# A change to a kernel

A Trainium2 kernel in Tile for eight cores. Each change is traced through the code before it is run; then its result is given, and at the end why.

## The inputs

From the reference program:

~~~python
D_MODEL = 1024
BATCH = 1
SEQ = 1024
DEPTH = 2
HEAD_DIM = 64
DIFF_HEADS = D_MODEL // (4 * HEAD_DIM)
FOX_HEADS = D_MODEL // (2 * HEAD_DIM)
DIFF_QK = DIFF_HEADS * 2 * HEAD_DIM
DIFF_V = DIFF_HEADS * 2 * HEAD_DIM
FOX_QK = FOX_HEADS * HEAD_DIM
FOX_V = FOX_HEADS * HEAD_DIM
ATTN_IN_SPLIT = (DIFF_QK, DIFF_QK, DIFF_V, FOX_QK, FOX_QK, FOX_V, FOX_HEADS)
ATTN_IN_WIDTH = sum(ATTN_IN_SPLIT)
ATTN_OUT_WIDTH = DIFF_V + FOX_V
Q_BLOCK = 128
FORGET_BIAS_INIT = 3.0
RNN_BLOCK_W = 128
RNN_WIDTH = (4 * D_MODEL // 3) // RNN_BLOCK_W * RNN_BLOCK_W
RNN_BLOCKS = RNN_WIDTH // RNN_BLOCK_W
CONV_WIDTH = 4
RG_C = 8.0
D_FF = 4 * D_MODEL
PLE_DIM = 256
N_ATTN_LAYERS = (DEPTH + 1) // 2
N_REC_LAYERS = DEPTH // 2
NORM_EPS = 1e-6
SUBLN_EPS = 1e-5
kernel_name = "hybrid_diff_fox_rglru_block"
~~~

## The kernel

This version passes the check below. Parts that the changes do not touch are left out, as marked.

~~~python
import math
import numpy as np
import ml_dtypes
from concourse import mybir
import concourse.bass as bass
from concourse.libnrt import PhysicalAddress, get_dma_mask_from_physical, logical_to_physical_core_id
from concourse.kernels.custom_comms.operand import DstId, remote_transfer
BF = mybir.dt.bfloat16
F32 = mybir.dt.float32
ACT = mybir.ActivationFunctionType
ALU = mybir.AluOpType
AX = mybir.AxisListType
ET = mybir.EngineType
G8 = [list(range(8))]
NEG = -1.0e30
LAM0 = 0.8 - 0.6 * math.exp(0.0)
RING = 13
NENG = 8
def input_shard_spec():
    tok = ("core_a", "core_b", "hbm")
    return {"x": (None, tok, None), "p": (None, None, tok, None)}
def _phys(logical, node_id_4):
    return logical_to_physical_core_id(logical, node_id_4, trn_type="TRN2")
def _to_rank0(arm):
    rank = arm.logical % 8
    dst = _phys(arm.logical - rank, arm.node_id_4)
    free = get_dma_mask_from_physical(int(arm) % 128, dst)
    engines = [e for e in range(16) if free >> e & 1][:NENG]
    assert len(engines) == NENG, (arm, free)
    return rank, PhysicalAddress.from_phys(dst), sum(1 << e for e in engines)
# ... lines 31 to 47 left out
        sl = 2.0 ** (-8.0 * (r // 2 + 1) / 4)
# ... lines 49 to 58 left out
def kernel(tc, ins, outs):
    nc = tc.nc
    PS = bass.MemoryType.PSUM
# ... lines 62 to 68 left out
    with (
        tc.tile_pool(name="cst", bufs=1) as cst,
        tc.tile_pool(name="wst", bufs=RING) as wst,
        tc.tile_pool(name="psa", bufs=4, space=PS) as psa,
# ... lines 73 to 75 left out
def _body(tc, nc, ins, outs, cst, wst, psa, pid, t_cb, t_cf, t_pc, t_aug, t_sel):
    V_, S_, P_, T_ = nc.vector, nc.scalar, nc.gpsimd, nc.tensor
    dma = nc.sync.dma_start
    cnt = [0]
    def nm(s):
        cnt[0] += 1
        return f"{s}_{cnt[0]}"
    def pa(shape=(128, 512), dt=F32):
        return psa.tile(list(shape), dt, name=nm("pa"), tag="pa")
    def pb(dt=F32):
        return psb.tile([128, 1024], dt, name=nm("pb"), tag="pb")
    YS = [slice(0, 512), slice(512, 768), slice(768, 1024)]
    def ytiles():
        return [psf.tile([128, 512], F32, name=nm("y"), tag="y")[:, 0:sl.stop - sl.start] for sl in YS]
    def wtile(dt=BF):
        return wst.tile([128, 4096 if dt == BF else 2048], dt, name=nm("w"), tag="w")
    def load_rows(src, r0, nk):
        t = wtile()
        v = t[:, 0:nk * 1024].rearrange("p (k n) -> p k n", n=1024)
        s = src[r0:r0 + nk * 128, :].rearrange("(k p) n -> p k n", p=128)
        for k in range(nk):
            dma(out=v[:, k], in_=s[:, k])
        return v
    def load_cols(src, c0, n):
        t = wtile()
        v = t[:, 0:8 * n].rearrange("p (k n) -> p k n", n=n)
        s = src[:, c0:c0 + n].rearrange("(k p) n -> p k n", p=128)
        for k in range(0, 8, 2):
            dma(out=v[:, k:k + 2], in_=s[:, k:k + 2])
        return v
    def exchange(i, out, in_, **pat):
        inc = cc.remote_dma_broadcast_einops(out, in_, remote_sem=cc.sems[i], **pat)
        cc.wait_inc(cc.sems[i], inc, acquire=[out])
    gscr = cst.tile([128, 8], BF, name="gscr")
    gscr32 = cst.tile([128, 1], F32, name="gscr32")
    def gate_loads(i, src):
        dma(out=gscr[:, i:i + 1] if src.dtype == BF else gscr32[:], in_=src)
    sA = tc.tile_pool(name="sA", bufs=1)
    sa = sA.__enter__()
    evD = cst.tile([128, 8, 128], BF, name="evD")
    evF = cst.tile([128, 8, 64], BF, name="evF")
    evH = cst.tile([128, 8, 30], BF, name="evH")
    evC = cst.tile([128, 8, 20], F32, name="evC")
    xg = [sa.tile([128, 8, 256], BF, name=f"xg{j}") for j in range(4)]
    ccm = tc.collective(replica_groups=G8, shared_outs=[t[:] for t in xg] + [evD[:], evF[:], evH[:], evC[:]], sems=8)
    cc = ccm.__enter__()
    wqk = sa.tile([128, 8, 256], BF, name="wqk")
    wv = sa.tile([128, 8, 193], BF, name="wv")
    def wcols(c0):
        return ins["attn_w_in"][0, :, c0].rearrange("(k p) n -> p k n", p=128)
    xo = cst.tile([128, 1024], BF, name="xo")
    cb = cst.tile([128, 384], BF, name="cb")
    ident, mN, onesb = cb[:, 0:128], cb[:, 128:256], cb[:, 256:384]
    prow0 = sa.tile([8, 128], BF, name="prow0")
# ... lines 130 to 136 left out
    mineX = [sa.tile([128, 256], BF, name=f"mineX{j}") for j in range(4)]
    eps6 = cst.tile([128, 1], F32, name="eps6")
    V_.memset(eps6[:], 1e-6)
    tiny = cst.tile([128, 1], F32, name="tiny")
    V_.memset(tiny[:], 1e-30)
    mhalf = cst.tile([128, 8], F32, name="mhalf")
    V_.memset(mhalf[:], -0.5)
    zeros8 = cst.tile([128, 8], F32, name="zeros8")
    V_.memset(zeros8[:], 0.0)
    kc = sa.tile([128, 8, 70], BF, name="kc")
    qc = sa.tile([128, 8, 70], BF, name="qc")
    P_.memset(kc[:], 0.0)
    P_.memset(qc[:], 0.0)
    P_.memset(kc[:, :, 67:70], 1.0)
    P_.memset(qc[:, :, 64:67], 1.0)
    junk = sa.tile([128, 1024], BF, name="junk")
    ss = sa.tile([128, 1], F32, name="ss")
    rs = sa.tile([128, 1], F32, name="rs")
    V = sa.tile([128, 8, 193], BF, name="V")
    z18 = sa.tile([128, 18], F32, name="z18")
    g0 = sa.tile([128, 8], F32, name="g0")
    S_.activation(junk[:], xo[:], ACT.Square, scale=1.0 / 32, accum_out=ss[:])
    V_.tensor_scalar(rs[:], ss[:], 1e-6, None, op0=ALU.add)
    P_.tensor_tensor(rs[:], rs[:], mhalf[:, 0:1], ALU.pow)
# ... lines 161 to 163 left out
    rsh = sa.tile([128, 1], BF, name="rsh")
    rsl = sa.tile([128, 1], F32, name="rsl")
    dgh = sa.tile([128, 128], BF, name="dgh")
    dgl = sa.tile([128, 128], BF, name="dgl")
# ... lines 168 to 171 left out
    for j in range(4):
# ... lines 173 to 177 left out
        for i in range(2):
            k = 2 * j + i
            if j % 2 == 0:
                V_.tensor_scalar(mineX[j][:, i * 128:(i + 1) * 128], hp[:, i * 128:(i + 1) * 128], g0[:, k:k + 1], None, op0=ALU.mult)
            else:
                S_.mul(mineX[j][:, i * 128:(i + 1) * 128], hp[:, i * 128:(i + 1) * 128], g0[:, k:k + 1])
        exchange(j, xg[j][:], mineX[j][:], repeat="R p f -> S p R f")
    gate_loads(0, mineX[3][:, 0:1])
    dma(out=wv[:, :, 0:64], in_=wcols(bass.ds(pid * 64 + 2560, 64)))
    dma(out=wv[:, :, 64:65], in_=wcols(bass.ds(pid + 3072, 1)))
    dma(out=wv[:, :, 65:193], in_=wcols(bass.ds((pid // 2) * 128 + 1024, 128)))
    prow = sa.tile([128, 128], BF, name="prow")
# ... lines 190 to 195 left out
    bfg = sa.tile([128, 1], BF, name="bfg")
    dma(out=bfg[:], in_=ins["attn_b_forget"][0:1, bass.ds(pid, 1)].to_broadcast([128, 1]))
    cf = cst.tile([128, 384], F32, name="cf")
    dma(out=cf[:], in_=t_cf[:, :])
    tri32, ones32, id32 = cf[:, 0:128], cf[:, 128:256], cf[:, 256:384]
    qTd = sa.tile([70, 1024], BF, name="qTd")
    kTd = sa.tile([70, 1024], BF, name="kTd")
    qTf = sa.tile([70, 1024], BF, name="qTf")
    kTf = sa.tile([70, 1024], BF, name="kTf")
    dma(out=qTd[64:70, :], in_=t_aug[bass.ds(pid, 1), 0:6, :].rearrange("o r t -> (o r) t"))
    dma(out=kTd[64:70, :], in_=t_aug[bass.ds(pid, 1), 6:12, :].rearrange("o r t -> (o r) t"))
    lqk = cst.tile([128, 4, 64], BF, name="lqk")
# ... lines 208 to 213 left out
    pl = cst.tile([128, 2, 256], BF, name="pl")
    dma(out=pl[:], in_=ins["p"][:, 0, :, :].rearrange("l t c -> t l c"))
    gbc = cst.tile([128, 6, 1024], BF, name="gbc")
# ... lines 217 to 220 left out
    pcm = cst.tile([128, 20], F32, name="pcm")
    dma(out=pcm[:], in_=t_pc[bass.ds(pid, 1), :, :].rearrange("o p f -> (o p) f"))
    bias3 = cst.tile([128, 3, 128], BF, name="bias3")
# ... lines 224 to 226 left out
    sel = cst.tile([128, 10, 128], BF, name="sel")
# ... lines 228 to 247 left out
    def v_x(tb):
        ps = pa()
        for k in range(8):
            T_.matmul(ps[:, 0:193], xg[k // 2][:, tb, (k % 2) * 128:(k % 2 + 1) * 128], wv[:, k, :], start=(k == 0), stop=(k == 7))
        V_.tensor_copy(z18[:, tb:tb + 1], ps[:, 64:65])
        S_.copy(V[:, tb, :], ps[:, 0:193])
        P_.memset(V[:, tb, 64:65], 1.0)
    pcol = cst.tile([128, 128], F32, name="pcol")
    g_mix1 = pcol[:, 0:8]
    g_mlp = [pcol[:, 16:24], pcol[:, 24:32]]
    bf32 = sa.tile([128, 1], F32, name="bf32")
    e18 = sa.tile([128, 18], F32, name="e18")
    def pcol_prep():
        pp = pa((128, 128), BF)
        T_.transpose(pp[:], prow[:], ident)
        V_.tensor_copy(pcol[:], pp[:])
        V_.tensor_copy(bf32[:], bfg[:])
    def fox_prep0():
        V_.tensor_scalar(z18[:, 0:8], z18[:, 0:8], bf32[:], None, op0=ALU.add)
        V_.tensor_copy(z18[:, 8:18], pcol[:, 72:82])
        S_.activation(e18[:], z18[:], ACT.Abs)
        S_.activation(e18[:], e18[:], ACT.Exp, scale=-1.0)
        S_.activation(e18[:], e18[:], ACT.Ln, bias=1.0)
    lf = sa.tile([128, 18], F32, name="lf")
    ex = sa.tile([128, 8], F32, name="ex")
    cc32 = sa.tile([128, 8], F32, name="cc32")
    ls4 = cst.tile([128, 10], F32, name="ls4")
    def fox_prep1():
        V_.scalar_tensor_tensor(lf[:], z18[:], 0.0, e18[:], op0=ALU.min, op1=ALU.subtract)
        V_.tensor_scalar(ls4[:], lf[:, 8:18], 4.0, None, op0=ALU.mult)
        V_.memset(ex[:, 0:1], 0.0)
        V_.tensor_tensor_scan(ex[:, 1:8], lf[:, 0:7], zeros8[:, 0:7], 0.0, op0=ALU.add, op1=ALU.add)
        cps = pa((128, 8), F32)
        T_.matmul(cps[:], tri32, lf[:, 0:8], start=True, stop=False)
        T_.matmul(cps[:], ones32, ex[:], start=False, stop=True)
        return cps
    def fox_prep2(cps):
        V_.tensor_copy(cc32[:], cps[:])
        for i in range(3):
            V_.tensor_copy(qc[:, :, 67 + i], cc32[:])
            V_.tensor_scalar(kc[:, :, 64 + i], qc[:, :, 67 + i], -1.0, None, op0=ALU.mult)
            if i < 2:
                V_.tensor_tensor(cc32[:], cc32[:], qc[:, :, 67 + i], ALU.subtract)
    def fox_prep3(cols, dst):
        rp = pa((128, 1024), BF)
        for b in range(8):
            T_.transpose(rp[0:70, b * 128:(b + 1) * 128], cols[:, b, :], ident)
        S_.copy(dst[64:70, :], rp[64:70, :])
    mineD = cst.tile([128, 8, 128], BF, name="mineD")
    mineF = cst.tile([128, 8, 64], BF, name="mineF")
    db = cst.tile([128, 4, 128], BF, name="db")
    oT = cst.tile([128, 8, 128], BF, name="oT")
    sP = tc.tile_pool(name="sP", bufs=4)
    sp = sP.__enter__()
    psB = tc.tile_pool(name="psb", bufs=2, space=bass.MemoryType.PSUM)
    psb = psB.__enter__()
    blocks = [(0, i) for i in range(8)] + [(1, i) for i in range(7, -1, -1)]
    st = {}
    def a_nat(b):
        m, i = blocks[b]
        qT, kT = ((qTd, kTd), (qTf, kTf))[m]
        w = (i + 1) * 128
        q = qT[0:70, i * 128:(i + 1) * 128]
        sn = pb()
        for c in range(0, w, 512):
            e = min(c + 512, w)
            T_.matmul(sn[:, c:e], q, kT[0:70, c:e], start=True, stop=(e != w))
        T_.matmul(sn[:, w - 128:w], ident, mN, start=False, stop=True)
        nmx = sp.tile([128, 1], F32, name=nm("nmx"), tag="nmx")
        V_.tensor_reduce(nmx[:], sn[:, 0:w], axis=AX.X, op=ALU.max, negate=True)
        pN = sp.tile([128, 1024], BF, name=nm("pN"), tag="pN")
        S_.activation(pN[:, 0:w], sn[:, 0:w], ACT.Exp, bias=nmx[:])
        st[b] = (w, pN)
    def a_tr(b):
        w, pN = st[b]
        tT = pa((128, 1024), BF)
        for c in range(0, w, 128):
            T_.transpose(tT[:, c:c + 128], pN[:, c:c + 128], ident)
        pT = sp.tile([128, 1024], BF, name=nm("pT"), tag="pT", bufs=3)
        V_.tensor_copy(pT[:, 0:w], tT[:, 0:w])
        st[b] = (w, pT)
    def a_pv(b):
        m, i = blocks[b]
        w, pT = st.pop(b)
        c0, vw, sc, oc, mine = ((64, 129, 0, 1, mineD), (0, 65, 64, 0, mineF))[m]
        o = pa((128, 256), F32)
        for j in range(i + 1):
            T_.matmul(o[:, 0:vw], pT[:, j * 128:(j + 1) * 128], V[:, j, c0:c0 + vw], start=(j == 0), stop=(j == i))
        rc = sp.tile([128, 1], F32, name=nm("rc"), tag="rc")
        V_.reciprocal(rc[:], o[:, sc:sc + 1])
        S_.mul(mine[:, i, :], o[:, oc:oc + vw - 1], rc[:])
    nlam = cst.tile([128, 1], F32, name="nlam")
    sg8 = cst.tile([128, 1], F32, name="sg8")
    def lam_prep():
        lt = sa.tile([128, 64], F32, name="lt")
        lsum = sa.tile([128, 2], F32, name="lsum")
        for i in range(2):
            V_.tensor_tensor(lt[:], lqk[:, 2 * i, :], lqk[:, 2 * i + 1, :], ALU.mult)
            V_.tensor_reduce(lsum[:, i:i + 1], lt[:], axis=AX.X, op=ALU.add)
        S_.activation(lsum[:], lsum[:], ACT.Exp)
        V_.scalar_tensor_tensor(nlam[:], lsum[:, 1:2], -LAM0, lsum[:, 0:1], op0=ALU.add, op1=ALU.subtract)
        V_.tensor_scalar(sg8[:], pcol[:, 82:83], 1.0 - LAM0, None, op0=ALU.mult)
    d32 = sa.tile([128, 4, 128], F32, name="d32")
    dsq = sa.tile([128, 4, 128], F32, name="dsq")
    dss = sa.tile([128, 4], F32, name="dss")
    def combine1():
        evv = evD[:].rearrange("p (h m) f -> p h m f", m=2)
        V_.scalar_tensor_tensor(d32[:], evv[:, :, 1, :], nlam[:], evv[:, :, 0, :], op0=ALU.mult, op1=ALU.add)
        V_.tensor_tensor(dsq[:], d32[:], d32[:], ALU.mult)
        V_.tensor_reduce(dss[:], dsq[:], axis=AX.X, op=ALU.add)
        V_.tensor_scalar(dss[:], dss[:], 1.0 / 128, 1e-5, op0=ALU.mult, op1=ALU.add)
        P_.tensor_tensor(dss[:], dss[:], mhalf[:, 0:4], ALU.pow)
    def combine2():
        V_.tensor_tensor(db[:], d32[:], dss[:].unsqueeze(2).to_broadcast([128, 4, 128]), ALU.mult)
        tpd = pa((128, 512), BF)
        for k in range(4):
            T_.transpose(tpd[:, k * 128:(k + 1) * 128], db[:, k, :], ident)
        S_.mul(oT[:, 0:4, :], tpd[:].rearrange("p (k t) -> p k t", k=4), sg8[:])
    cps = None
    for s in range(19):
        if s < 16:
            a_nat(s)
        if s == 0:
# ... lines 371 to 375 left out
            a_tr(s - 2)
        if s >= 3:
            a_pv(s - 3)
        if s == 3:
            fox_prep0()
        if s == 4:
            cps = fox_prep1()
        if s == 5:
            fox_prep2(cps)
        if s == 6:
            fox_prep3(kc, kTf)
            fox_prep3(qc, qTf)
        if s == 9:
            lam_prep()
        if s == 10:
            exchange(4, evD[:], mineD[:], rearrange="R P S F -> S P R F")
        if s == 15:
            combine1()
        if s == 16:
            combine2()
    exchange(5, evF[:], mineF[:], rearrange="R P S F -> S P R F")
    psB.__exit__(None, None, None)
    psF = tc.tile_pool(name="psf", bufs=4, space=bass.MemoryType.PSUM)
    psf = psF.__enter__()
    sP.__exit__(None, None, None)
    sA.__exit__(None, None, None)
    sB = tc.tile_pool(name="sB", bufs=1)
    sb = sB.__enter__()
    m = ytiles()
    for y, sl in zip(m, YS):
        for k in range(4):
            T_.matmul(y, oT[:, k, :], wout[0][:, k, sl], start=(k == 0), stop=False)
    ehs = []
    def ple_proj(l):
        tp = pa((128, 256), BF)
        for k in range(2):
            T_.transpose(tp[:, k * 128:(k + 1) * 128], pl[:, l, k * 128:(k + 1) * 128], ident)
        pT2 = sb.tile([128, 256], BF, name=nm("plT"), tag="plT")
        V_.tensor_copy(pT2[:], tp[:])
        ej = sb.tile([128, 1024], BF, name=nm("ej"), tag="jk", bufs=2)
        es = sb.tile([128, 2], F32, name=nm("es"))
        er = cst.tile([128, 1024], BF, name=nm("er"))
        for hf in range(2):
            sl = slice(hf * 512, (hf + 1) * 512)
            ep = pa()
            for k in range(2):
                T_.matmul(ep[:], pT2[:, k * 128:(k + 1) * 128], wproj[:, l, k, sl], start=(k == 0), stop=(k == 1))
            S_.activation(ej[:, sl], ep[:], ACT.Square, scale=1.0 / 32, accum_out=es[:, hf:hf + 1])
            V_.tensor_tensor(er[:, sl], ep[:], gbc[:, l, sl], ALU.mult)
        r1 = sb.tile([128, 1], F32, name=nm("er1"))
        V_.scalar_tensor_tensor(r1[:], es[:, 0:1], eps6[:], es[:, 1:2], op0=ALU.add, op1=ALU.add)
        P_.tensor_tensor(r1[:], r1[:], mhalf[:, 0:1], ALU.pow)
        ehs.append((er, r1))
    def ple_scale(l):
        er, r1 = ehs[l]
        V_.tensor_scalar(er[:], er[:], r1[:], 0.5, op0=ALU.mult, op1=ALU.mult)
    ple_proj(0)
    tpf = pa((128, 512), BF)
    for k in range(4):
        T_.transpose(tpf[:, k * 128:(k + 1) * 128], evF[:, 2 * k:2 * k + 2, :].rearrange("p a b -> p (a b)"), ident)
    V_.tensor_copy(oT[:, 4:8, :], tpf[:].rearrange("p (k t) -> p k t", k=4))
    for y, sl in zip(m, YS):
        for k in range(4):
            T_.matmul(y, oT[:, 4 + k, :], wout[1][:, k, sl], start=False, stop=(k == 3))
    class H:
        pass
    def evac_T(hT, tp, q, gain):
        dst = hT[:, 2 * q:2 * q + 2, :]
        src = tp[:].rearrange("p (k t) -> p k t", k=2)
        if gain is None:
            if q % 2 == 0:
                V_.tensor_copy(dst, src)
            else:
                S_.copy(dst, src)
        elif q % 2 == 0:
            V_.tensor_tensor(dst, src, gain[:, 2 * q:2 * q + 2].unsqueeze(2).to_broadcast([128, 2, 128]), ALU.mult)
        else:
            for k in range(2):
                S_.mul(hT[:, 2 * q + k, :], tp[:, k * 128:(k + 1) * 128], gain[:, 2 * q + k:2 * q + k + 1])
    def tr_q(hb, q):
        tp = pa((128, 256), BF)
        for k in range(2):
            kk = 2 * q + k
            T_.transpose(tp[:, k * 128:(k + 1) * 128], hb[:, kk * 128:(kk + 1) * 128], ident)
        return tp
    def post_norm(y, g, h, hb, epst, gain, filler=None, keep=True):
        hp = [pa(), pa()]
        for k in range(8):
            T_.matmul(hp[k // 4][:, (k % 4) * 128:(k % 4 + 1) * 128], hb[:, k * 128:(k + 1) * 128], ident, start=(k % 4 == 0), stop=False)
        s3 = sb.tile([128, 3], F32, name=nm("s3"))
        r = sb.tile([128, 2], F32, name=nm("r"))
        jk = sb.tile([128, 1024], BF, name=nm("jk"), tag="jk", bufs=2)
        yg = sb.tile([128, 1024], BF, name=nm("yg"), tag="yg", bufs=2)
        for i, sl in enumerate(YS):
            S_.activation(jk[:, sl], y[i], ACT.Square, scale=1.0 / 32, accum_out=s3[:, i:i + 1])
        for i in range(2):
            V_.tensor_tensor(yg[:, YS[i]], y[i], g[:, YS[i]], ALU.mult)
        V_.scalar_tensor_tensor(r[:, 0:1], s3[:, 0:1], epst, s3[:, 1:2], op0=ALU.add, op1=ALU.add)
        V_.tensor_tensor(r[:, 1:2], r[:, 0:1], s3[:, 2:3], ALU.add)
        P_.tensor_tensor(r[:, 1:2], r[:, 1:2], mhalf[:, 0:1], ALU.pow)
        V_.tensor_tensor(yg[:, YS[2]], y[2], g[:, YS[2]], ALU.mult)
        dr = sb.tile([128, 128], BF, name=nm("dr"), tag="dr", bufs=2)
        V_.tensor_scalar(dr[:], ident, r[:, 1:2], None, op0=ALU.mult)
        if filler is not None:
            filler()
        hT = sb.tile([128, 8, 128], BF, name=nm("hT"), tag="hT", bufs=2)
        for k in range(8):
            T_.matmul(hp[k // 4][:, (k % 4) * 128:(k % 4 + 1) * 128], yg[:, k * 128:(k + 1) * 128], dr[:], start=False, stop=(k % 4 == 3))
        for i in range(2):
            src = hp[0][:, i * 256:(i + 1) * 256].rearrange("p (k t) -> p k t", k=2)
            if gain is None:
                V_.tensor_copy(hT[:, 2 * i:2 * i + 2, :], src)
            else:
                V_.tensor_tensor(hT[:, 2 * i:2 * i + 2, :], src, gain[:, 2 * i:2 * i + 2].unsqueeze(2).to_broadcast([128, 2, 128]), ALU.mult)
        if gain is None:
            for i in range(2):
                S_.copy(hT[:, 4 + 2 * i:6 + 2 * i, :], hp[1][:, i * 256:(i + 1) * 256].rearrange("p (k t) -> p k t", k=2))
        else:
            for k in range(4):
                S_.mul(hT[:, 4 + k, :], hp[1][:, k * 128:(k + 1) * 128], gain[:, 4 + k:5 + k])
        hn = sb.tile([128, 1024], F32, name=nm("h"), tag="h", bufs=2)
        V_.scalar_tensor_tensor(hn[:], yg[:], r[:, 1:2], h[:], op0=ALU.mult, op1=ALU.add)
        if not keep:
            return None, hT, hn
        hbn = sb.tile([128, 1024], BF, name=nm("hb"), tag="hb", bufs=2)
        S_.copy(hbn[:], hn[:])
        return hbn, hT, hn
    def meansq(hb):
        v = sb.tile([128, 1], F32, name=nm("v"))
        jk = sb.tile([128, 1024], BF, name=nm("jk"), tag="jk", bufs=2)
        S_.activation(jk[:], hb[:], ACT.Square, scale=1.0 / 32, accum_out=v[:])
        V_.tensor_scalar(v[:], v[:], 1e-6, None, op0=ALU.add)
        return v
    def mlp(hb, hT, l, side, gate=None):
        f = ytiles()
        epsv = sb.tile([128, 1], F32, name=nm("epsv"))
        acts = {}
        def down(c, i):
            a, wd = acts[c]
            for j in range(4):
                T_.matmul(f[i], a[:, j * 128:(j + 1) * 128], wd[:, j, YS[i]], start=(c == 0 and j == 0), stop=(c == 7 and j == 3))
        for c in range(8):
            wu = load_cols(ins["mlp_w_up"][l], c * 512, 512)
            if c == 0 and gate is not None:
                gate()
            wd = load_rows(ins["mlp_w_down"][l], c * 512, 4)
            a = sb.tile([128, 512], BF, name=nm("a"), tag="act", bufs=3)
            u = pa()
            for i in range(32):
                j, k = (i % 4, i // 4) if c == 0 else (i // 8, i % 8)
                T_.matmul(u[:, j * 128:(j + 1) * 128], wu[:, k, j * 128:(j + 1) * 128], hT[:, k, :], start=(i == 0), stop=(i == 31))
            r = sb.tile([128, 512], F32, name=nm("r"), tag="relu", bufs=2)
            S_.activation(r[:], u[:], ACT.Relu)
            V_.scalar_tensor_tensor(a[:], u[:], 0.0, r[:], op0=ALU.max, op1=ALU.mult)
            acts[c] = (a, wd)
            if c == 1:
                v = meansq(hb)
                V_.scalar_tensor_tensor(epsv[:], v[:], 1e-6, v[:], op0=ALU.mult, op1=ALU.mult)
            if 1 <= c <= 6:
                for i in range(3):
                    down(c - 1, i)
            side(c)
        for i in range(3):
            down(6, i)
            down(7, i)
        return f, epsv
    def ple(hT, he, l, nq, done, last=False):
        wg = [load_rows(ins["ple_w_gate"][l], 0, 4), load_rows(ins["ple_w_gate"][l], 512, 4)]
        t = sb.tile([128, 1024], F32, name=nm("t"), tag="t", bufs=1)
        ob = sb.tile([128, 1024], BF, name=nm("hb"), tag="hb", bufs=2)
        hn = sb.tile([128, 1024], F32, name=nm("h"), tag="h", bufs=2)
        W = 1024 // nq
        for q in range(nq):
            sl = slice(q * W, (q + 1) * W)
            z = pa((128, W), F32)
            for k in range(8):
                T_.matmul(z[:], hT[:, k, :], wg[k // 4][:, k % 4, sl], start=(k == 0), stop=(k == 7))
            S_.activation(t[:, sl], z[:], ACT.Tanh, scale=0.5)
            V_.tensor_tensor(t[:, sl], t[:, sl], ehs[l][0][:, sl], ALU.mult)
            V_.tensor_tensor(ob[:, sl], t[:, sl], he[:, sl], ALU.add)
            done(q, sl, ob)
        if last:
            return None, None
        V_.tensor_tensor(hn[:], t[:], he[:], ALU.add)
        return ob, hn
    h1b, h1T, h1 = post_norm(m, gbc[:, 2, :], xo, xo, eps6[:], g_mlp[0], filler=lambda: ple_proj(1))
    diagw = wtile()[:].rearrange("p (i t) -> p i t", t=128)
    diagw2 = sb.tile([128, 8, 128], BF, name="diagw2")
    def dgw(i):
        return diagw[:, i, :] if i < 32 else diagw2[:, i - 32, :]
    def side0(c):
        if c == 0:
            ple_scale(0)
            ple_scale(1)
        for i in range(c * 5, c * 5 + 5):
            V_.tensor_scalar(dgw(i), ident, pcol[:, 32 + i:33 + i], None, op0=ALU.mult)
    def add_e(h, l):
        he = sb.tile([128, 1024], F32, name=nm("he"), tag="he", bufs=1)
        V_.tensor_tensor(he[:], h[:], ehs[l][0][:], ALU.add)
        return he
    hes = {}
    def side0b(c):
        side0(c)
        if c == 2:
            hes[0] = add_e(h1, 0)
    f0, ev0 = mlp(h1b, h1T, 0, side0b)
    _, h2T, he0 = post_norm(f0, gbc[:, 3, :], hes[0], h1b, ev0[:], None, keep=False)
    hT3 = sb.tile([128, 8, 128], BF, name="hT3", tag="hT", bufs=2)
    v4 = sb.tile([128, 4], F32, name="v4")
    rtp = {}
    def done0(q, sl, ob):
        if q >= 1:
            p0 = (q - 1) * 256
            S_.activation(jk3[:, p0:p0 + 256], ob[:, p0:p0 + 256], ACT.Square, scale=1.0 / 32, accum_out=v4[:, q - 1:q])
            rtp[q - 1] = tr_q(ob, q - 1)
            evac_T(hT3, rtp[q - 1], q - 1, g_mix1)
    jk3 = sb.tile([128, 1024], BF, name="jk3", tag="jk", bufs=2)
    h3b, h3 = ple(h2T, he0, 0, 4, done0)
    done0(4, None, h3b)
    rst = sb.tile([128, 1], F32, name="rst")
    V_.tensor_reduce(rst[:], v4[:], axis=AX.X, op=ALU.add)
    V_.tensor_scalar(rst[:], rst[:], 1e-6, None, op0=ALU.add)
    P_.tensor_tensor(rst[:], rst[:], mhalf[:, 0:1], ALU.pow)
    dg = sb.tile([128, 128], F32, name="dg")
    V_.tensor_scalar(dg[:], id32, rst[:], None, op0=ALU.mult)
    rb = sb.tile([128, 128], F32, name="rb")
    grp = [(0, 4), (4, 4), (8, 2)]
    w_in = ins["rec_w_in"][0]
    xr = sb.tile([128, 10, 131], BF, name="xr")
    def rec_mm(c0, n0, nn, wu=None):
        if wu is None:
            wu = load_cols(w_in, c0 + n0 * 128, nn * 128)
        u = pa()
        order = [(j, k) for j in range(nn) for k in range(8)] if c0 + n0 != 1280 else [(j, k) for k in range(8) for j in range(nn)]
        for i, (j, k) in enumerate(order):
            T_.matmul(u[:, j * 128:(j + 1) * 128], wu[:, k, j * 128:(j + 1) * 128], hT3[:, k, :], start=(i == 0), stop=(i == len(order) - 1))
        return u[:, 0:nn * 128].rearrange("p (n t) -> p n t", n=nn)
    def rbv(nn):
        return rb[:].unsqueeze(1).to_broadcast([128, nn, 128])
    us = [rec_mm(1280, *grp[0]), rec_mm(1280, *grp[1])]
# ... lines 616 to 619 left out
    for (n0, nn), u in zip(grp, us):
        V_.tensor_tensor(xr[:, n0:n0 + nn, 3:131], u, rbv(nn), ALU.mult)
    mineH = sb.tile([128, 30], BF, name="mineH")
    V_.tensor_copy(mineH[:].rearrange("p (n t) -> p n t", t=3), xr[:, :, 128:131])
    wys = [load_cols(w_in, n0 * 128, nn * 128) for (n0, nn) in grp]
    wgx = wtile()[:, 0:2560].rearrange("p (g n j) -> p g n j", g=2, n=10)
    dma(out=wgx[:, 0], in_=ins["rec_wx"][0].rearrange("n i j -> i n j"))
    dma(out=wgx[:, 1], in_=ins["rec_wa"][0].rearrange("n i j -> i n j"))
    wro = [load_rows(ins["rec_w_out"][0], 0, 4), load_rows(ins["rec_w_out"][0], 512, 4), load_rows(ins["rec_w_out"][0], 1024, 2)]
    exchange(6, evH[:], mineH[:], repeat="R p f -> S p R f")
    gate_loads(1, evH[:, 7, 0:1])
    f5 = lambda: wtile(F32)[:, 0:1280].rearrange("p (n t) -> p n t", n=10)
    yz, tx, la, tl, aD = f5(), f5(), f5(), f5(), f5()
    zD = sb.tile([128, 10, 128], F32, name="zD")
    P_.memset(zD[:], 0.0)
    ygel = sb.tile([128, 10, 128], BF, name="ygel")
    for (n0, nn), wy in zip(grp, wys):
        u = rec_mm(0, n0, nn, wy)
        V_.tensor_tensor(yz[:, n0:n0 + nn, :], u, rbv(nn), ALU.mult)
        S_.activation(ygel[:, n0:n0 + nn, :], yz[:, n0:n0 + nn, :], ACT.Gelu_apprx_tanh)
    warm = sb.tile([128, 1], F32, name="warm")
    S_.activation(warm[:], eps6[:], ACT.Exp)
    hsel = sb.tile([128, 30, 8], F32, name="hsel")
    V_.tensor_tensor(hsel[:], evH[:].rearrange("p r f -> p f r"), pcm[:, 8:16].unsqueeze(1).to_broadcast([128, 30, 8]), ALU.mult)
    with nc.allow_low_precision("one nonzero term"):
        V_.tensor_reduce(xr[:, :, 0:3], hsel[:].rearrange("p (n t) r -> p n t r", t=3), axis=AX.X, op=ALU.add)
    xc = sb.tile([128, 10, 128], BF, name="xc")
    for (n0, nn) in grp:
        u = pa()
        for j in range(nn):
# ... lines 650 to 653 left out
            T_.matmul(o, bias3[:, 0, :], sel[:, n, :], start=False, stop=True)
        V_.tensor_copy(xc[:, n0:n0 + nn, :], u[:, 0:nn * 128].rearrange("p (n t) -> p n t", n=nn))
    mineC = sb.tile([128, 20], F32, name="mineC")
    def gate(gi, n0, nn):
        u = pa()
        for j in range(nn):
            n = n0 + j
            o = u[:, j * 128:(j + 1) * 128]
            T_.matmul(o, wgx[:, gi, n, :], xc[:, n, :], start=True, stop=False)
            T_.matmul(o, bias3[:, 1 + gi, :], sel[:, n, :], start=False, stop=True)
        return u[:, 0:nn * 128].rearrange("p (n t) -> p n t", n=nn)
    gs = [slice(n0, n0 + nn) for (n0, nn) in grp]
    def flat(t, sl):
        return t[:, sl, :].rearrange("p n t -> p (n t)")
    def stage1(i):
        sl, nn = gs[i], grp[i][1]
        uv = gate(1, *grp[i])
        S_.activation(la[:, sl, :], uv, ACT.Tanh, scale=0.5)
        V_.scalar_tensor_tensor(la[:, sl, :], la[:, sl, :], 1.0, ls4[:, sl].unsqueeze(2).to_broadcast([128, nn, 128]), op0=ALU.add, op1=ALU.mult)
    def stage2(i):
        sl = gs[i]
        S_.activation(aD[:, sl, :], la[:, sl, :], ACT.Exp)
        S_.activation(tl[:, sl, :], la[:, sl, :], ACT.Tanh)
        P_.tensor_tensor(yz[:, sl, :], aD[:, sl, :], aD[:, sl, :], ALU.mult)
        P_.tensor_copy(zD[:, sl, 0:1], aD[:, sl, 0:1])
        P_.memset(aD[:, sl, 0:1], 0.0)
    def stage3(i):
        sl = gs[i]
        n0, nn = grp[i]
        V_.scalar_tensor_tensor(tl[:, sl, :], yz[:, sl, :], 1.0, tl[:, sl, :], op0=ALU.add, op1=ALU.mult)
        V_.tensor_tensor_scan(flat(la, sl), flat(aD, sl), flat(zD, sl), 0.0, op0=ALU.mult, op1=ALU.add)
        V_.tensor_scalar(tl[:, sl, 0:1], tl[:, sl, 0:1], pcm[:, 17:18], pcm[:, 16:17], op0=ALU.mult, op1=ALU.subtract)
        S_.copy(mineC[:, n0:n0 + nn], la[:, sl, 127])
    def stage4(i):
        sl = gs[i]
        uv = gate(0, *grp[i])
        S_.activation(tx[:, sl, :], uv, ACT.Tanh, scale=0.5)
        P_.tensor_scalar(tx[:, sl, :], tx[:, sl, :], 1.0, None, op0=ALU.add)
        P_.tensor_tensor(tx[:, sl, :], tx[:, sl, :], xc[:, sl, :], ALU.mult)
    stage1(0)
    stage1(1)
    stage2(0)
    stage1(2)
    stage2(1)
    stage2(2)
    stage4(0)
    stage4(1)
    stage4(2)
    stage3(0)
    stage3(1)
    stage3(2)
    hl = yz
    cA = la
    for sl in gs:
        S_.activation(tl[:, sl, :], tl[:, sl, :], ACT.Sqrt, scale=-0.25, bias=tiny[:])
    S_.activation(warm[:], eps6[:], ACT.Exp)
    for i, sl in enumerate(gs):
        n0, nn = grp[i]
        V_.tensor_tensor(tx[:, sl, :], tx[:, sl, :], tl[:, sl, :], ALU.mult)
        V_.tensor_tensor_scan(flat(hl, sl), flat(aD, sl), flat(tx, sl), 0.0, op0=ALU.mult, op1=ALU.add)
        V_.tensor_copy(mineC[:, 10 + n0:10 + n0 + nn], hl[:, sl, 127])
    exchange(7, evC[:], mineC[:], repeat="R p f -> S p R f")
    hy = sb.tile([128, 10, 128], BF, name="hy")
    cy = sb.tile([128, 10, 128], BF, name="cy")
    for sl in gs:
        P_.tensor_tensor(hl[:, sl, :], hl[:, sl, :], ygel[:, sl, :], ALU.mult)
        V_.tensor_tensor(cy[:, sl, :], cA[:, sl, :], ygel[:, sl, :], ALU.mult)
    cAs = sb.tile([128, 10, 8], F32, name="cAs")
    cHs = sb.tile([128, 10, 8], F32, name="cHs")
    mk = pcm[:, 0:8].unsqueeze(1).to_broadcast([128, 10, 8])
    V_.scalar_tensor_tensor(cAs[:], evC[:, :, 0:10].rearrange("p r n -> p n r"), -1.0, mk, op0=ALU.add, op1=ALU.mult)
    V_.tensor_scalar(cAs[:], cAs[:], 1.0, None, op0=ALU.add)
    V_.memset(cAs[:, :, 0:1], 0.0)
    V_.tensor_tensor(cHs[:], evC[:, :, 10:20].rearrange("p r n -> p n r"), mk, ALU.mult)
    car = sb.tile([128, 80], F32, name="car")
    V_.tensor_tensor_scan(car[:], cAs[:].rearrange("p n r -> p (n r)"), cHs[:].rearrange("p n r -> p (n r)"), 0.0, op0=ALU.mult, op1=ALU.add)
    car3 = car[:].rearrange("p (n r) -> p n r", r=8)
    ccm.__exit__(None, None, None)
    m2 = ytiles()
    def rout(n, i):
        T_.matmul(m2[i], hy[:, n, :], wro[n // 4][:, n % 4, YS[i]], start=(n == 0), stop=(n == 9))
    for n in range(10):
        V_.scalar_tensor_tensor(hy[:, n, :], cy[:, n, :], car3[:, n, 7:8], hl[:, n, :], op0=ALU.mult, op1=ALU.add)
    for n in range(4):
        for i in range(3):
            rout(n, i)
    for i in range(3):
        for n in range(4, 10):
            rout(n, i)
    h4b, h4T, h4 = post_norm(m2, gbc[:, 4, :], h3, h3b, eps6[:], g_mlp[1])
    evO = []
    def side1(c):
        if c == 2:
            hes[1] = add_e(h4, 1)
        if c in (5, 6):
            for q in range(2):
                evO.append(wtile()[:, 0:2048].rearrange("p (r f) -> p r f", r=8))
                P_.memset(evO[-1], 0.0)
    f1, ev1 = mlp(h4b, h4T, 1, side1, gate=lambda: gate_loads(2, mineC[:, 19:20]))
    narm = 128 if all(_phys(c, 0) == _phys(c, 1) for c in range(128)) else 512
    with tc.collective(replica_groups=G8, shared_outs=evO, sems=4) as cc:
        _, h5T, he1 = post_norm(f1, gbc[:, 5, :], hes[1], h4b, ev1[:], None, keep=False)
        def done1(q, sl, ob):
            for arm in tc.SwitchCoreId([ET.Pool], n=narm):
                rank, pa0, engines = _to_rank0(arm)
                if rank == 0:
                    if q == 0:
                        cc.wait_entry_barrier(synchronizes=evO)
                    cc.wait_inc(cc.sems[q], 7 * NENG, acquire=[evO[q]])
                else:
                    cc.remote_dma_fused([remote_transfer(dst_ids=[DstId(rid=pa0.rid, pnc=pa0.pnc)], dma_engine_mask=engines,
                                                         remote_sem=cc.sems[q].sem, src=ob[:, sl], dst=evO[q][:, rank, :])])
            dma(out=outs[0][0, 0:128, sl], in_=ob[:, sl])
            dma(out=outs[0][0, 128:1024, sl].rearrange("(r p) f -> p r f", p=128), in_=evO[q][:, 1:8, :])
# ... lines 768 to 771 left out
~~~

## The check

Each version is built for the chip and then run in the instruction-level simulator with its race detector on. The run must end, and the outputs must be finite and agree with the reference within bounds. A version can fail by a data race, a semaphore race, a deadlock, NaN or inf, wrong values, a read of memory that it has not written, or a refusal by the build. The simulator fills memory that was never written with NaN and refuses most reads of bytes that still belong to an earlier tile. Tile gives a tile its slot at its first write; tiles of one tag take their slots in the order in which the code first writes them, while other ready work may be reordered; a deadlock over slots is found when the kernel is built.

## Change 1, to the kernel above

~~~diff
--- before.py
+++ after.py
@@ -14,7 +14,7 @@
 G8 = [list(range(8))]
 NEG = -1.0e30
 LAM0 = 0.8 - 0.6 * math.exp(0.0)
-RING = 13
+RING = 16
 NENG = 8
 def input_shard_spec():
     tok = ("core_a", "core_b", "hbm")
@@ -112,12 +112,13 @@
         dma(out=gscr[:, i:i + 1] if src.dtype == BF else gscr32[:], in_=src)
     sA = tc.tile_pool(name="sA", bufs=1)
     sa = sA.__enter__()
-    evD = cst.tile([128, 8, 128], BF, name="evD")
-    evF = cst.tile([128, 8, 64], BF, name="evF")
+    evD = sa.tile([128, 8, 128], BF, name="evD")
+    evF = sa.tile([128, 8, 64], BF, name="evF")
     evH = cst.tile([128, 8, 30], BF, name="evH")
     evC = cst.tile([128, 8, 20], F32, name="evC")
-    xg = [sa.tile([128, 8, 256], BF, name=f"xg{j}") for j in range(4)]
-    ccm = tc.collective(replica_groups=G8, shared_outs=[t[:] for t in xg] + [evD[:], evF[:], evH[:], evC[:]], sems=8)
+    xgt = [wtile(), wtile()]
+    xg = [xgt[j // 2][:, (j % 2) * 2048:(j % 2 + 1) * 2048].rearrange("p (r f) -> p r f", r=8) for j in range(4)]
+    ccm = tc.collective(replica_groups=G8, shared_outs=xg + [evD[:], evF[:], evH[:], evC[:]], sems=8)
     cc = ccm.__enter__()
     wqk = sa.tile([128, 8, 256], BF, name="wqk")
     wv = sa.tile([128, 8, 193], BF, name="wv")
@@ -181,7 +182,7 @@
                 V_.tensor_scalar(mineX[j][:, i * 128:(i + 1) * 128], hp[:, i * 128:(i + 1) * 128], g0[:, k:k + 1], None, op0=ALU.mult)
             else:
                 S_.mul(mineX[j][:, i * 128:(i + 1) * 128], hp[:, i * 128:(i + 1) * 128], g0[:, k:k + 1])
-        exchange(j, xg[j][:], mineX[j][:], repeat="R p f -> S p R f")
+        exchange(j, xg[j], mineX[j][:], repeat="R p f -> S p R f")
     gate_loads(0, mineX[3][:, 0:1])
     dma(out=wv[:, :, 0:64], in_=wcols(bass.ds(pid * 64 + 2560, 64)))
     dma(out=wv[:, :, 64:65], in_=wcols(bass.ds(pid + 3072, 1)))
@@ -284,24 +285,24 @@
     def fox_prep2(cps):
         V_.tensor_copy(cc32[:], cps[:])
         for i in range(3):
-            V_.tensor_copy(qc[:, :, 67 + i], cc32[:])
-            V_.tensor_scalar(kc[:, :, 64 + i], qc[:, :, 67 + i], -1.0, None, op0=ALU.mult)
+            P_.tensor_copy(qc[:, :, 67 + i], cc32[:])
+            P_.tensor_scalar(kc[:, :, 64 + i], qc[:, :, 67 + i], -1.0, None, op0=ALU.mult)
             if i < 2:
-                V_.tensor_tensor(cc32[:], cc32[:], qc[:, :, 67 + i], ALU.subtract)
+                P_.tensor_tensor(cc32[:], cc32[:], qc[:, :, 67 + i], ALU.subtract)
     def fox_prep3(cols, dst):
         rp = pa((128, 1024), BF)
         for b in range(8):
             T_.transpose(rp[0:70, b * 128:(b + 1) * 128], cols[:, b, :], ident)
         S_.copy(dst[64:70, :], rp[64:70, :])
-    mineD = cst.tile([128, 8, 128], BF, name="mineD")
-    mineF = cst.tile([128, 8, 64], BF, name="mineF")
-    db = cst.tile([128, 4, 128], BF, name="db")
-    oT = cst.tile([128, 8, 128], BF, name="oT")
+    mineD = sa.tile([128, 8, 128], BF, name="mineD")
+    mineF = sa.tile([128, 8, 64], BF, name="mineF")
+    db = sa.tile([128, 4, 128], BF, name="db")
+    oT = sa.tile([128, 8, 128], BF, name="oT")
     sP = tc.tile_pool(name="sP", bufs=4)
     sp = sP.__enter__()
     psB = tc.tile_pool(name="psb", bufs=2, space=bass.MemoryType.PSUM)
     psb = psB.__enter__()
-    blocks = [(0, i) for i in range(8)] + [(1, i) for i in range(7, -1, -1)]
+    blocks = [(0, i) for i in range(7, -1, -1)] + [(1, i) for i in range(7, -1, -1)]
     st = {}
     def a_nat(b):
         m, i = blocks[b]
@@ -364,6 +365,9 @@
             T_.transpose(tpd[:, k * 128:(k + 1) * 128], db[:, k, :], ident)
         S_.mul(oT[:, 0:4, :], tpd[:].rearrange("p (k t) -> p k t", k=4), sg8[:])
     cps = None
+    pre0 = {}
+    def load_mlp(l, c):
+        return load_cols(ins["mlp_w_up"][l], c * 512, 512), load_rows(ins["mlp_w_down"][l], c * 512, 4)
     for s in range(19):
         if s < 16:
             a_nat(s)
@@ -376,43 +380,44 @@
             a_tr(s - 2)
         if s >= 3:
             a_pv(s - 3)
-        if s == 3:
+        if s == 1:
+            lam_prep()
+        if s == 4:
             fox_prep0()
-        if s == 4:
+        if s == 5:
             cps = fox_prep1()
-        if s == 5:
+        if s == 6:
             fox_prep2(cps)
-        if s == 6:
+        if s == 7:
             fox_prep3(kc, kTf)
             fox_prep3(qc, qTf)
-        if s == 9:
-            lam_prep()
         if s == 10:
             exchange(4, evD[:], mineD[:], rearrange="R P S F -> S P R F")
+            pre0[0] = load_mlp(0, 0)
+            gate_loads(1, evD[:, 7, 0:1])
+            pre0[1] = load_mlp(0, 1)
+            pre0[2] = load_mlp(0, 2)
         if s == 15:
             combine1()
-        if s == 16:
+        if s == 17:
             combine2()
     exchange(5, evF[:], mineF[:], rearrange="R P S F -> S P R F")
+    gate_loads(2, evF[:, 7, 0:1])
     psB.__exit__(None, None, None)
     psF = tc.tile_pool(name="psf", bufs=4, space=bass.MemoryType.PSUM)
     psf = psF.__enter__()
-    sP.__exit__(None, None, None)
-    sA.__exit__(None, None, None)
-    sB = tc.tile_pool(name="sB", bufs=1)
-    sb = sB.__enter__()
     m = ytiles()
     for y, sl in zip(m, YS):
         for k in range(4):
             T_.matmul(y, oT[:, k, :], wout[0][:, k, sl], start=(k == 0), stop=False)
     ehs = []
-    def ple_proj(l):
+    def ple_proj(l, sb):
         tp = pa((128, 256), BF)
         for k in range(2):
             T_.transpose(tp[:, k * 128:(k + 1) * 128], pl[:, l, k * 128:(k + 1) * 128], ident)
-        pT2 = sb.tile([128, 256], BF, name=nm("plT"), tag="plT")
+        pT2 = sb.tile([128, 256], BF, name=nm("plT"))
         V_.tensor_copy(pT2[:], tp[:])
-        ej = sb.tile([128, 1024], BF, name=nm("ej"), tag="jk", bufs=2)
+        ej = sb.tile([128, 1024], BF, name=nm("ej"), tag="jk")
         es = sb.tile([128, 2], F32, name=nm("es"))
         er = cst.tile([128, 1024], BF, name=nm("er"))
         for hf in range(2):
@@ -429,7 +434,7 @@
     def ple_scale(l):
         er, r1 = ehs[l]
         V_.tensor_scalar(er[:], er[:], r1[:], 0.5, op0=ALU.mult, op1=ALU.mult)
-    ple_proj(0)
+    ple_proj(0, sa)
     tpf = pa((128, 512), BF)
     for k in range(4):
         T_.transpose(tpf[:, k * 128:(k + 1) * 128], evF[:, 2 * k:2 * k + 2, :].rearrange("p a b -> p (a b)"), ident)
@@ -437,6 +442,10 @@
     for y, sl in zip(m, YS):
         for k in range(4):
             T_.matmul(y, oT[:, 4 + k, :], wout[1][:, k, sl], start=False, stop=(k == 3))
+    sP.__exit__(None, None, None)
+    sA.__exit__(None, None, None)
+    sB = tc.tile_pool(name="sB", bufs=1)
+    sb = sB.__enter__()
     class H:
         pass
     def evac_T(hT, tp, q, gain):
@@ -464,7 +473,7 @@
             T_.matmul(hp[k // 4][:, (k % 4) * 128:(k % 4 + 1) * 128], hb[:, k * 128:(k + 1) * 128], ident, start=(k % 4 == 0), stop=False)
         s3 = sb.tile([128, 3], F32, name=nm("s3"))
         r = sb.tile([128, 2], F32, name=nm("r"))
-        jk = sb.tile([128, 1024], BF, name=nm("jk"), tag="jk", bufs=2)
+        jk = sb.tile([128, 1024], BF, name=nm("jk"), tag="jk")
         yg = sb.tile([128, 1024], BF, name=nm("yg"), tag="yg", bufs=2)
         for i, sl in enumerate(YS):
             S_.activation(jk[:, sl], y[i], ACT.Square, scale=1.0 / 32, accum_out=s3[:, i:i + 1])
@@ -502,11 +511,11 @@
         return hbn, hT, hn
     def meansq(hb):
         v = sb.tile([128, 1], F32, name=nm("v"))
-        jk = sb.tile([128, 1024], BF, name=nm("jk"), tag="jk", bufs=2)
+        jk = sb.tile([128, 1024], BF, name=nm("jk"), tag="jk")
         S_.activation(jk[:], hb[:], ACT.Square, scale=1.0 / 32, accum_out=v[:])
         V_.tensor_scalar(v[:], v[:], 1e-6, None, op0=ALU.add)
         return v
-    def mlp(hb, hT, l, side, gate=None):
+    def mlp(hb, hT, l, side, pre):
         f = ytiles()
         epsv = sb.tile([128, 1], F32, name=nm("epsv"))
         acts = {}
@@ -515,10 +524,7 @@
             for j in range(4):
                 T_.matmul(f[i], a[:, j * 128:(j + 1) * 128], wd[:, j, YS[i]], start=(c == 0 and j == 0), stop=(c == 7 and j == 3))
         for c in range(8):
-            wu = load_cols(ins["mlp_w_up"][l], c * 512, 512)
-            if c == 0 and gate is not None:
-                gate()
-            wd = load_rows(ins["mlp_w_down"][l], c * 512, 4)
+            wu, wd = pre[c] if c in pre else load_mlp(l, c)
             a = sb.tile([128, 512], BF, name=nm("a"), tag="act", bufs=3)
             u = pa()
             for i in range(32):
@@ -541,7 +547,7 @@
         return f, epsv
     def ple(hT, he, l, nq, done, last=False):
         wg = [load_rows(ins["ple_w_gate"][l], 0, 4), load_rows(ins["ple_w_gate"][l], 512, 4)]
-        t = sb.tile([128, 1024], F32, name=nm("t"), tag="t", bufs=1)
+        t = sb.tile([128, 1024], F32, name=nm("t"), tag="he")
         ob = sb.tile([128, 1024], BF, name=nm("hb"), tag="hb", bufs=2)
         hn = sb.tile([128, 1024], F32, name=nm("h"), tag="h", bufs=2)
         W = 1024 // nq
@@ -558,7 +564,7 @@
             return None, None
         V_.tensor_tensor(hn[:], t[:], he[:], ALU.add)
         return ob, hn
-    h1b, h1T, h1 = post_norm(m, gbc[:, 2, :], xo, xo, eps6[:], g_mlp[0], filler=lambda: ple_proj(1))
+    h1b, h1T, h1 = post_norm(m, gbc[:, 2, :], xo, xo, eps6[:], g_mlp[0], filler=lambda: ple_proj(1, sb))
     diagw = wtile()[:].rearrange("p (i t) -> p i t", t=128)
     diagw2 = sb.tile([128, 8, 128], BF, name="diagw2")
     def dgw(i):
@@ -578,7 +584,7 @@
         side0(c)
         if c == 2:
             hes[0] = add_e(h1, 0)
-    f0, ev0 = mlp(h1b, h1T, 0, side0b)
+    f0, ev0 = mlp(h1b, h1T, 0, side0b, pre0)
     _, h2T, he0 = post_norm(f0, gbc[:, 3, :], hes[0], h1b, ev0[:], None, keep=False)
     hT3 = sb.tile([128, 8, 128], BF, name="hT3", tag="hT", bufs=2)
     v4 = sb.tile([128, 4], F32, name="v4")
@@ -589,7 +595,7 @@
             S_.activation(jk3[:, p0:p0 + 256], ob[:, p0:p0 + 256], ACT.Square, scale=1.0 / 32, accum_out=v4[:, q - 1:q])
             rtp[q - 1] = tr_q(ob, q - 1)
             evac_T(hT3, rtp[q - 1], q - 1, g_mix1)
-    jk3 = sb.tile([128, 1024], BF, name="jk3", tag="jk", bufs=2)
+    jk3 = sb.tile([128, 1024], BF, name="jk3", tag="jk")
     h3b, h3 = ple(h2T, he0, 0, 4, done0)
     done0(4, None, h3b)
     rst = sb.tile([128, 1], F32, name="rst")
@@ -627,18 +633,14 @@
     dma(out=wgx[:, 1], in_=ins["rec_wa"][0].rearrange("n i j -> i n j"))
     wro = [load_rows(ins["rec_w_out"][0], 0, 4), load_rows(ins["rec_w_out"][0], 512, 4), load_rows(ins["rec_w_out"][0], 1024, 2)]
     exchange(6, evH[:], mineH[:], repeat="R p f -> S p R f")
-    gate_loads(1, evH[:, 7, 0:1])
+    pre1 = {0: load_mlp(1, 0)}
+    gate_loads(3, evH[:, 7, 0:1])
     f5 = lambda: wtile(F32)[:, 0:1280].rearrange("p (n t) -> p n t", n=10)
     yz, tx, la, tl, aD = f5(), f5(), f5(), f5(), f5()
-    zD = sb.tile([128, 10, 128], F32, name="zD")
-    P_.memset(zD[:], 0.0)
     ygel = sb.tile([128, 10, 128], BF, name="ygel")
-    for (n0, nn), wy in zip(grp, wys):
-        u = rec_mm(0, n0, nn, wy)
-        V_.tensor_tensor(yz[:, n0:n0 + nn, :], u, rbv(nn), ALU.mult)
-        S_.activation(ygel[:, n0:n0 + nn, :], yz[:, n0:n0 + nn, :], ACT.Gelu_apprx_tanh)
     warm = sb.tile([128, 1], F32, name="warm")
     S_.activation(warm[:], eps6[:], ACT.Exp)
+    u0 = rec_mm(0, *grp[0], wys[0])
     hsel = sb.tile([128, 30, 8], F32, name="hsel")
     V_.tensor_tensor(hsel[:], evH[:].rearrange("p r f -> p f r"), pcm[:, 8:16].unsqueeze(1).to_broadcast([128, 30, 8]), ALU.mult)
     with nc.allow_low_precision("one nonzero term"):
@@ -654,6 +656,8 @@
             T_.matmul(o, bias3[:, 0, :], sel[:, n, :], start=False, stop=True)
         V_.tensor_copy(xc[:, n0:n0 + nn, :], u[:, 0:nn * 128].rearrange("p (n t) -> p n t", n=nn))
     mineC = sb.tile([128, 20], F32, name="mineC")
+    a0 = sb.tile([128, 10], F32, name="a0")
+    sla = sb.tile([128, 10], F32, name="sla")
     def gate(gi, n0, nn):
         u = pa()
         for j in range(nn):
@@ -675,49 +679,58 @@
         S_.activation(aD[:, sl, :], la[:, sl, :], ACT.Exp)
         S_.activation(tl[:, sl, :], la[:, sl, :], ACT.Tanh)
         P_.tensor_tensor(yz[:, sl, :], aD[:, sl, :], aD[:, sl, :], ALU.mult)
-        P_.tensor_copy(zD[:, sl, 0:1], aD[:, sl, 0:1])
+        P_.tensor_copy(a0[:, sl], aD[:, sl, 0])
         P_.memset(aD[:, sl, 0:1], 0.0)
     def stage3(i):
         sl = gs[i]
-        n0, nn = grp[i]
         V_.scalar_tensor_tensor(tl[:, sl, :], yz[:, sl, :], 1.0, tl[:, sl, :], op0=ALU.add, op1=ALU.mult)
-        V_.tensor_tensor_scan(flat(la, sl), flat(aD, sl), flat(zD, sl), 0.0, op0=ALU.mult, op1=ALU.add)
         V_.tensor_scalar(tl[:, sl, 0:1], tl[:, sl, 0:1], pcm[:, 17:18], pcm[:, 16:17], op0=ALU.mult, op1=ALU.subtract)
-        S_.copy(mineC[:, n0:n0 + nn], la[:, sl, 127])
     def stage4(i):
         sl = gs[i]
         uv = gate(0, *grp[i])
         S_.activation(tx[:, sl, :], uv, ACT.Tanh, scale=0.5)
-        P_.tensor_scalar(tx[:, sl, :], tx[:, sl, :], 1.0, None, op0=ALU.add)
-        P_.tensor_tensor(tx[:, sl, :], tx[:, sl, :], xc[:, sl, :], ALU.mult)
+    def stage5(i):
+        sl = gs[i]
+        V_.scalar_tensor_tensor(tx[:, sl, :], tx[:, sl, :], 1.0, xc[:, sl, :], op0=ALU.add, op1=ALU.mult)
+    def suml(i):
+        sl = gs[i]
+        V_.tensor_reduce(sla[:, sl], la[:, sl, :], axis=AX.X, op=ALU.add)
     stage1(0)
     stage1(1)
     stage2(0)
     stage1(2)
+    suml(0)
     stage2(1)
+    suml(1)
     stage2(2)
     stage4(0)
+    stage3(0)
     stage4(1)
+    stage5(0)
+    stage3(1)
+    suml(2)
+    S_.activation(mineC[:, 0:10], sla[:], ACT.Exp)
     stage4(2)
-    stage3(0)
-    stage3(1)
     stage3(2)
+    stage5(1)
+    us = [u0, rec_mm(0, *grp[1], wys[1]), rec_mm(0, *grp[2], wys[2])]
     hl = yz
-    cA = la
     for sl in gs:
         S_.activation(tl[:, sl, :], tl[:, sl, :], ACT.Sqrt, scale=-0.25, bias=tiny[:])
-    S_.activation(warm[:], eps6[:], ACT.Exp)
+    S_.activation(warm[:], eps6[:], ACT.Gelu_apprx_tanh)
     for i, sl in enumerate(gs):
         n0, nn = grp[i]
-        V_.tensor_tensor(tx[:, sl, :], tx[:, sl, :], tl[:, sl, :], ALU.mult)
+        (V_ if i == 0 else P_).tensor_tensor(tx[:, sl, :], tx[:, sl, :], tl[:, sl, :], ALU.mult)
+        if i == 0:
+            stage5(2)
         V_.tensor_tensor_scan(flat(hl, sl), flat(aD, sl), flat(tx, sl), 0.0, op0=ALU.mult, op1=ALU.add)
         V_.tensor_copy(mineC[:, 10 + n0:10 + n0 + nn], hl[:, sl, 127])
     exchange(7, evC[:], mineC[:], repeat="R p f -> S p R f")
+    gate_loads(4, evC[:, 7, 0:1])
+    for (n0, nn), u in zip(grp, us):
+        V_.tensor_tensor(la[:, n0:n0 + nn, :], u, rbv(nn), ALU.mult)
+        S_.activation(ygel[:, n0:n0 + nn, :], la[:, n0:n0 + nn, :], ACT.Gelu_apprx_tanh)
     hy = sb.tile([128, 10, 128], BF, name="hy")
-    cy = sb.tile([128, 10, 128], BF, name="cy")
-    for sl in gs:
-        P_.tensor_tensor(hl[:, sl, :], hl[:, sl, :], ygel[:, sl, :], ALU.mult)
-        V_.tensor_tensor(cy[:, sl, :], cA[:, sl, :], ygel[:, sl, :], ALU.mult)
     cAs = sb.tile([128, 10, 8], F32, name="cAs")
     cHs = sb.tile([128, 10, 8], F32, name="cHs")
     mk = pcm[:, 0:8].unsqueeze(1).to_broadcast([128, 10, 8])
@@ -732,13 +745,19 @@
     m2 = ytiles()
     def rout(n, i):
         T_.matmul(m2[i], hy[:, n, :], wro[n // 4][:, n % 4, YS[i]], start=(n == 0), stop=(n == 9))
-    for n in range(10):
-        V_.scalar_tensor_tensor(hy[:, n, :], cy[:, n, :], car3[:, n, 7:8], hl[:, n, :], op0=ALU.mult, op1=ALU.add)
-    for n in range(4):
-        for i in range(3):
-            rout(n, i)
+    cx = sb.tile([128, 10], F32, name="cx")
+    V_.tensor_tensor(cx[:], a0[:], car3[:, :, 7], ALU.mult)
+    V_.tensor_tensor(tx[:, :, 0], tx[:, :, 0], cx[:], ALU.add)
+    for g, sl in enumerate(gs):
+        n0, nn = grp[g]
+        V_.tensor_tensor_scan(flat(hl, sl), flat(aD, sl), flat(tx, sl), 0.0, op0=ALU.mult, op1=ALU.add)
+        V_.tensor_tensor(hy[:, sl, :], hl[:, sl, :], ygel[:, sl, :], ALU.mult)
+        if g < 2:
+            for n in range(n0, n0 + nn):
+                for i in range(3):
+                    rout(n, i)
     for i in range(3):
-        for n in range(4, 10):
+        for n in range(8, 10):
             rout(n, i)
     h4b, h4T, h4 = post_norm(m2, gbc[:, 4, :], h3, h3b, eps6[:], g_mlp[1])
     evO = []
@@ -749,7 +768,7 @@
             for q in range(2):
                 evO.append(wtile()[:, 0:2048].rearrange("p (r f) -> p r f", r=8))
                 P_.memset(evO[-1], 0.0)
-    f1, ev1 = mlp(h4b, h4T, 1, side1, gate=lambda: gate_loads(2, mineC[:, 19:20]))
+    f1, ev1 = mlp(h4b, h4T, 1, side1, pre1)
     narm = 128 if all(_phys(c, 0) == _phys(c, 1) for c in range(128)) else 512
     with tc.collective(replica_groups=G8, shared_outs=evO, sems=4) as cc:
         _, h5T, he1 = post_norm(f1, gbc[:, 5, :], hes[1], h4b, ev1[:], None, keep=False)
~~~

### Trace

1. Hunks in order.
- `RING` 13 to 16: pool `wst`, tag "w".
- `evD`, `evF` move from `cst` to `sa`. `xg` becomes four half views of two `wtile()`s, and the `exchange` operand follows.
- `fox_prep2` moves from `V_` to `P_`.
- `mineD`, `mineF`, `db`, `oT` move to `sa`. The order of the first eight blocks is reversed.
- `pre0`/`load_mlp` are added, with new slots in the `s` loop and new gates using `gscr` columns 1 and 2.
- `ple_proj(l, sb)`: the first call uses `sa`. The exits of `sP` and `sA` come later.
- Tag "jk" goes to one buffer, and `t` shares tag "he".
- `pre1` is added and `zD`, `cy` are removed. `u0` comes early and `us` late. New tiles are `a0`, `sla`, `cx`. The carry is applied through a second scan.

2. Slots of tag "w" in the recurrent part. As an upper bound, `diagw` 1, `wys` 3, `wgx` 1, `wro` 3, `pre1` 2 and `f5` 5 make 15 of 16. The weights behind `rec_mm(1280, ...)` are released by matmuls written earlier. `wys[1]` and `wys[2]` are now held until after `stage4(2)`, and the five F32 tiles still find slots. First writes of the F32 tiles run `la`, `aD`, `tl`, `yz`, `tx`, all after the `pre1` loads. No circular wait appears here.

3. Slots in the attention part. `xgt` takes 2, `wout` 2 and `pre0` 6, plus `wproj` if it is a ring tile (its line is left out). That is at most 11. `diagw` is first written by `side0(0)`, after `pre0`, giving 12. The load for c=3 takes 13 and 14, and c=4 takes 15 and 16. The c=5 load can use slots freed by `xgt`, whose readers are the projections. This closes.

4. Could a peer write `xg` into a slot in use? The ring is empty at the start, and `exchange(0..3)` waits with `acquire=[out]` before any read. Slot reuse comes after the readers of all four views, by which time all four counts have been met. `evD` and `evF` are read by `combine1` and the `tpf` transposes, both written before `sA.__exit__`. The semaphore indices 0 to 7 are unchanged.

5. `fox_prep2` on Pool: `cc32`, `qc` and `kc` are SBUF, and the only PSUM read, `V_.tensor_copy(cc32[:], cps[:])`, stays on Vector. Of the memory spaces the Trainium skill bars Pool only from PSUM, so the operands' places are legal. The values are the same three-term split. `fox_prep3` runs at s=7, and the first fox block is `a_nat(8)` at s=8, after `kTf` and `qTf` rows 64:70 are written.

6. Diff blocks: all eight blocks of `m=0` finish with `a_pv(7)` at s=10, before `exchange(4)` in the same trip. `o` uses `V` entries 0..7, and block 0 now needs all of them at s=3. The `v_x` calls sit in left-out lines 371 to 375, so their position cannot be checked. `sg8` reads `pcol[:, 82:83]` at s=1, and `pcol_prep` is also called in unseen lines.

7. PSUM: `psa` has 4 banks, `psb` 2×2, then `psf` 4. `u0` holds one bank through the gates, leaving three. At the end `us` holds three. Scalar evacuations release the gate banks without needing `us`. This closes.

8. Recurrence algebra: `mineC[:, 0:10]` is exp of the sum of `la`, which equals the old product, since `aD=exp(la)` and `zD` carried the first factor. `sla` 0:4, 4:8 and 8:10 are all written before the Exp. `a0` is copied before `P_.memset(aD[:, sl, 0:1], 0.0)`. The second scan starts each n with `aD=0` and `tx[...,0]+a0*carry`, which yields h plus the carried product. `stage5` runs once per group, each before its product with `tl`. `rout` covers n=0..7, then 8 and 9, for each i. Values hold.

9. Space, phase B, in bytes per partition with 32-byte padding. `wst` is 16×8192=131072. `cst` holds `gbc` 12288, two `er` 4096, `sel` 2560, `xo` 2048, `cf` 1536, `pl` 1024, `cb` 768, `bias3` 768, `evC` 640, `lqk` 512, `pcol` 512, `evH` 480, `pcm` 96, `ls4` 64 and small tiles 256, total 27648. Together that is 158720. The Trainium skill (SBUF page) gives 224 KiB less 16 KiB scratch, about 208 KiB; about 54,100 is left for the scoped pools. `sb`: "h" 8192, "hb", "hT", "yg", "relu", "he" 4096 each, "act" 3072, "jk" 2048, `diagw2` 2048, `xr` 2624, `ygel`, `xc`, `hy` 2560 each, and about 5000 of the rest: roughly 51100. It fits, by about 3 KiB.

10. Space, phase A, the peak with `sP` open beside `sA`.
- `evD`+`evF` 3072, `wqk` 4096, `wv` 3104, `prow0`+`prow` 512, `mineX` 2048: 12832.
- `kc`+`qc` 2240, `junk` 2048, `V` 3104, `dgh`+`dgl` 512: 20736.
- the four `qT`/`kT` tiles 8192: 28928.
- `z18`, `e18`, `lf` 288 and `ss`, `rs`, `g0`, `rsh`, `rsl`, `bfg`, `bf32`, `ex`, `cc32` 288: 29504.
- `mineD`, `mineF`, `db`, `oT` 6144: 35648.
- `lt`+`lsum` 288, `d32`+`dsq`+`dss` 4128: 40064.
- `ple_proj`: 512+2048+32+32=2624: 42688.
- `sp`: `pN` 4×2048, `pT` 3×2048, `nmx` 128, `rc` 128, which is 14592: 57280.
The sum 158720+57280=216000 exceeds about 212,800 by about 3,200.

11. Is the count consistent with the passing code? Before: `wst` 106496, `cst` 27648+9216=36864, and `sa`+`sp` 57280-9216-2624+16384=61824. That totals 205184, under the limit by about 7,600. The change adds 24576, and removes 16384 of `xg`, while moving 9216 between pools that are both open in this phase. With 2624 for `ple_proj`, the net is +10816, which matches 216000.

12. Could the second `er` be absent at this peak? Subtracting its 2048 leaves 213952, still about 1,100 above. Left-out lines can only add tiles. The builder's exact reserve is the one quantity not seen.

13. Forecast: the ordering, slots, banks and algebra hold. The fault met first is expected at build time, where phase A asks for more SBUF per partition than is usable once the ring has sixteen slots and the tiles of `ple_proj(0, sa)` are in `sa`. The margin is small, so some doubt remains.

Verdict before the run: the build refuses it (chance of passing: 38 in 100).

### Result

The version was refused by the build.

~~~text
ValueError: Not enough space for pool "sP" with 14.25 kb per partition, max_allocated=0 in MemoryType.SB. There was 11.15625 kb per partition left
Pool allocated at kernel.py:354
~~~

## Why change 1 failed

Another version passed the same check. Against the failing version (the hunks that bear on the fault; 6 others are left out):

~~~diff
--- before.py
+++ after.py
@@ -150,7 +150,7 @@
     P_.memset(qc[:], 0.0)
     P_.memset(kc[:, :, 67:70], 1.0)
     P_.memset(qc[:, :, 64:67], 1.0)
-    junk = sa.tile([128, 1024], BF, name="junk")
+    junk = sa.tile([128, 1024], BF, name="junk", tag="jk")
     ss = sa.tile([128, 1], F32, name="ss")
     rs = sa.tile([128, 1], F32, name="rs")
     V = sa.tile([128, 8, 193], BF, name="V")
@@ -298,7 +298,7 @@
     mineF = sa.tile([128, 8, 64], BF, name="mineF")
     db = sa.tile([128, 4, 128], BF, name="db")
     oT = sa.tile([128, 8, 128], BF, name="oT")
-    sP = tc.tile_pool(name="sP", bufs=4)
+    sP = tc.tile_pool(name="sP", bufs=3)
     sp = sP.__enter__()
     psB = tc.tile_pool(name="psb", bufs=2, space=bass.MemoryType.PSUM)
     psb = psB.__enter__()
~~~

The rule comes from the message: when pool `sP` is opened, its bytes per partition must fit beside the pools already open. `pN` takes 4×2048, `pT` 3×2048, and `nmx` and `rc` 128 each. That is 14592 bytes, the reported 14.25 kb. Only 11.15625 kb, or 11424 bytes, were left, so 3168 are missing.

The shortage follows from three edits:
- `RING = 16` adds 3×8192 = 24576.
- Moving `xg` into ring tiles returns only 4×4096 = 16384.
- `ple_proj(0, sa)` adds 512+2048+32+32 = 2624 to `sa`.

The net growth is 10816. Moving `evD`, `evF`, `mineD`, `mineF`, `db` and `oT` from `cst` to `sa` frees nothing here, because both pools are open. The passing kernel fitted with thirteen slots and with its `ple_proj` tiles in the later pool `sb`.

`tag="jk"` on `junk` lets it share the slot of `ej`, saving 2048. `bufs=3` on `sP` drops one `pN`, one `nmx` and one `rc`, saving 2112. Neither alone covers 3168, but together they give 4160. This is a real cure by arithmetic: fewer bytes are requested and the ring of sixteen stays.

On a chip. The build refuses this version, so no program exists and nothing reaches a chip.

The trace in hindsight. Steps 9 to 11 decided it: recounted, 158720+57280 = 216000 against about 212,800, an excess of about 3,200, and the 14592 for `sP` matches the message exactly. The message's excess is 3168. Step 12's doubt over the second `er` and step 13's doubt over the small margin are settled by the refusal. Step 3 guessed at the left-out `wproj` line. Step 6 left the `v_x` and `pcol_prep` calls open, and this result does not settle them. The slot, PSUM and algebra steps were not run for this version.

To carry over. When a change deepens a ring and keeps scoped pools open over more code, add up every pool open at the tightest point, counting only bytes that leave the whole set. Tiles moved between two open pools save nothing if they take slots of their own of the same size in the new pool.
